# MoE phase: the Pool engine's closing sequence that scatters the last two expert tiles

A Trainium2 kernel in raw Bass, reviewed for correctness before it was run.

## The reference

~~~python
import math
import jax, jax.numpy as jnp
from jax import lax
import numpy as np
D_MODEL = 1024
BATCH = 1
SEQ = 1024
DEPTH = 2
N_META = 16
N_A_LAYERS = DEPTH // 2
N_B_LAYERS = DEPTH - N_A_LAYERS
SSM_GROUP = 16
SSM_GROUPS = D_MODEL // SSM_GROUP
SSM_STATE = 64
DT_MIN = 1e-3
DT_MAX = 1e-1
HEAD_DIM = 64
N_Q_HEADS = D_MODEL // HEAD_DIM
N_KV_HEADS = 4
GQA_GROUP = N_Q_HEADS // N_KV_HEADS
KV_DIM = N_KV_HEADS * HEAD_DIM
WINDOW = 128
BLOCK = 128
PAD_FRONT = BLOCK - N_META
NEG = -1e30
N_EXPERT_GROUPS = 4
EXPERTS_PER_GROUP = 8
N_EXPERTS = N_EXPERT_GROUPS * EXPERTS_PER_GROUP
TOP_K = 2
D_EXPERT = D_MODEL // 2
MOE_BLOCK = 128
RMS_EPS = 1e-6
kernel_name = 'yoco_s5_swa_sink_hier_moe'
F32 = jnp.float32
def rmsnorm(x, g):
    xf = x.astype(F32)
    y = xf * lax.rsqrt(jnp.mean(xf * xf, axis=-1, keepdims=True) + RMS_EPS)
    return (y * g.astype(F32)).astype(x.dtype)
def s5_mixer(u, a_re, a_im, log_dt, b_re, b_im, c_re, c_im, d_skip, w_glu):
    bsz, L, _ = u.shape
    uf = u.astype(F32)
    ug = uf.reshape(bsz, L, SSM_GROUPS, SSM_GROUP).astype(jnp.complex64)
    lam = lax.complex(a_re.astype(F32), a_im.astype(F32))
    dt = jnp.exp(log_dt.astype(F32))[:, None]
    a_bar = jnp.exp(lam * dt)
    b = lax.complex(b_re.astype(F32), b_im.astype(F32))
    b_bar = ((a_bar - 1.0) / lam)[:, :, None] * b
    bu = jnp.einsum('blgc,gpc->blgp', ug, b_bar)
    a_seq = jnp.broadcast_to(a_bar, bu.shape)
    def combine(e1, e2):
        a1, s1 = e1
        a2, s2 = e2
        return a2 * a1, a2 * s1 + s2
    _, states = lax.associative_scan(combine, (a_seq, bu), axis=1)
    c = lax.complex(c_re.astype(F32), c_im.astype(F32))
    y = jnp.einsum('blgp,gcp->blgc', states, c).real.reshape(bsz, L, D_MODEL)
    z = jax.nn.gelu(y + d_skip.astype(F32) * uf).astype(u.dtype)
    val, gate = jnp.split(z @ w_glu, 2, axis=-1)
    return val * jax.nn.sigmoid(gate)
def to_blocks(t):
    t = jnp.pad(t, ((0, 0), (PAD_FRONT, 0)) + ((0, 0),) * (t.ndim - 2))
    return t.reshape((t.shape[0], t.shape[1] // BLOCK, BLOCK) + t.shape[2:])
def band_keys(tb):
    prev = jnp.pad(tb, ((0, 0), (1, 0), (0, 0), (0, 0), (0, 0)))[:, :-1]
    return jnp.concatenate([prev, tb], axis=2)
def shared_kv(h, w_kv, b_kv):
    bsz, L, _ = h.shape
    k, v = jnp.split(h @ w_kv + b_kv, 2, axis=-1)
    k = k.reshape(bsz, L, N_KV_HEADS, HEAD_DIM)
    v = v.reshape(bsz, L, N_KV_HEADS, HEAD_DIM)
    k_band = band_keys(to_blocks(k))
    v_band = band_keys(to_blocks(v))
    return k_band, v_band, k[:, :N_META], v[:, :N_META]
def swa_sink_attention(h, w_q, b_q, sinks, w_o, b_o, k_band, v_band, k_meta, v_meta):
    bsz, L, _ = h.shape
    q = (h @ w_q + b_q).reshape(bsz, L, N_KV_HEADS, GQA_GROUP, HEAD_DIM)
    qb = to_blocks(q)
    nb = qb.shape[1]
    scale = HEAD_DIM ** -0.5
    s_band = jnp.einsum('bnqkgd,bnskd->bnkgqs', qb, k_band).astype(F32) * scale
    s_meta = jnp.einsum('bnqkgd,bmkd->bnkgqm', qb, k_meta).astype(F32) * scale
    qpos = jnp.arange(nb)[:, None] * BLOCK + jnp.arange(BLOCK)[None, :]
    kpos = jnp.arange(nb)[:, None] * BLOCK - BLOCK + jnp.arange(2 * BLOCK)[None, :]
    diff = qpos[:, :, None] - kpos[:, None, :]
    band_ok = (kpos[:, None, :] >= BLOCK) & (diff >= 0) & (diff < WINDOW)
    mpos = PAD_FRONT + jnp.arange(N_META)
    meta_ok = mpos[None, None, :] <= qpos[:, :, None]
    s_band = jnp.where(band_ok[None, :, None, None], s_band, NEG)
    s_meta = jnp.where(meta_ok[None, :, None, None], s_meta, NEG)
    sink = sinks.astype(F32).reshape(1, 1, N_KV_HEADS, GQA_GROUP, 1, 1)
    sink = jnp.broadcast_to(sink, s_meta.shape[:-1] + (1,))
    probs = jax.nn.softmax(jnp.concatenate([sink, s_meta, s_band], axis=-1), axis=-1)
    p_meta = probs[..., 1:1 + N_META].astype(v_band.dtype)
    p_band = probs[..., 1 + N_META:].astype(v_band.dtype)
    o = (jnp.einsum('bnkgqm,bmkd->bnqkgd', p_meta, v_meta)
         + jnp.einsum('bnkgqs,bnskd->bnqkgd', p_band, v_band))
    o = o.reshape(bsz, nb * BLOCK, D_MODEL)[:, PAD_FRONT:]
    return o @ w_o + b_o
def hier_moe(h, w_grp, b_grp, w_exp, b_exp, w_gate, w_up, w_down):
    bsz, L, D = h.shape
    t = h.reshape(-1, D)
    T = t.shape[0]
    grp_prob = jax.nn.softmax((t @ w_grp + b_grp).astype(F32), axis=-1)
    p_g, g_idx = lax.top_k(grp_prob, 1)
    exp_logits = (t @ w_exp + b_exp).astype(F32).reshape(T, N_EXPERT_GROUPS, EXPERTS_PER_GROUP)
    sel_idx = jnp.broadcast_to(g_idx[:, :, None], (T, 1, EXPERTS_PER_GROUP))
    sel_logits = jnp.take_along_axis(exp_logits, sel_idx, axis=1)[:, 0]
    q_top, e_local = lax.top_k(jax.nn.softmax(sel_logits, axis=-1), TOP_K)
    q_top = q_top / jnp.sum(q_top, axis=-1, keepdims=True)
    gates = p_g * q_top
    experts = g_idx * EXPERTS_PER_GROUP + e_local
    n_assign = T * TOP_K
    flat_e = experts.reshape(-1)
    flat_tok = jnp.repeat(jnp.arange(T), TOP_K)
    flat_gate = gates.reshape(-1)
    order = jnp.argsort(flat_e)
    se = flat_e[order]
    stok = flat_tok[order]
    sgate = flat_gate[order]
    counts = jnp.bincount(flat_e, length=N_EXPERTS)
    padded = (counts + MOE_BLOCK - 1) // MOE_BLOCK * MOE_BLOCK
    pad_end = jnp.cumsum(padded)
    pad_start = pad_end - padded
    start = jnp.cumsum(counts) - counts
    dest = pad_start[se] + jnp.arange(n_assign) - start[se]
    n_rows = (n_assign // MOE_BLOCK + 1 + N_EXPERTS) * MOE_BLOCK
    n_blk = n_rows // MOE_BLOCK
    row_tok = jnp.full((n_rows,), T, dtype=jnp.int32).at[dest].set(stok)
    t_pad = jnp.concatenate([t, jnp.zeros((1, D), t.dtype)], axis=0)
    xb = t_pad[row_tok].reshape(n_blk, MOE_BLOCK, D)
    blk_e = jnp.minimum(jnp.searchsorted(pad_end, jnp.arange(n_blk) * MOE_BLOCK, side='right'),
                        N_EXPERTS - 1)
    def run_block(args):
        xblk, e = args
        hid = jax.nn.silu(xblk @ w_gate[e]) * (xblk @ w_up[e])
        return hid @ w_down[e]
    yb = lax.map(run_block, (xb, blk_e)).reshape(n_rows, D)
    contrib = yb[dest] * sgate[:, None].astype(yb.dtype)
    out = jnp.zeros_like(t).at[stok].add(contrib)
    return out.reshape(bsz, L, D)
def setup_inputs(seed: int = 0) -> dict:
    key = jax.random.key(seed)
    ks = iter(jax.random.split(key, 40))
    nrm = lambda shape, s: jax.random.normal(next(ks), shape, F32) * s
    G, P, C = SSM_GROUPS, SSM_STATE, SSM_GROUP
    a_im0 = jnp.pi * jnp.arange(P, dtype=F32)
    return {
        'x': nrm((BATCH, SEQ, D_MODEL), 1.0),
        'meta_tokens': nrm((N_META, D_MODEL), 1.0),
        'norm_mix': 1.0 + nrm((DEPTH, D_MODEL), 0.02),
        'norm_ffn': 1.0 + nrm((DEPTH, D_MODEL), 0.02),
        'norm_kv': 1.0 + nrm((D_MODEL,), 0.02),
        'norm_final': 1.0 + nrm((D_MODEL,), 0.02),
        'ssm_a_re': -0.5 * jnp.exp(nrm((N_A_LAYERS, G, P), 0.05)),
        'ssm_a_im': a_im0 + nrm((N_A_LAYERS, G, P), 0.01),
        'ssm_log_dt': jax.random.uniform(next(ks), (N_A_LAYERS, G), F32,
                                         minval=math.log(DT_MIN), maxval=math.log(DT_MAX)),
        'ssm_b_re': nrm((N_A_LAYERS, G, P, C), (2 * C) ** -0.5),
        'ssm_b_im': nrm((N_A_LAYERS, G, P, C), (2 * C) ** -0.5),
        'ssm_c_re': nrm((N_A_LAYERS, G, C, P), P ** -0.5),
        'ssm_c_im': nrm((N_A_LAYERS, G, C, P), P ** -0.5),
        'ssm_d': nrm((N_A_LAYERS, D_MODEL), 1.0),
        'ssm_w_glu': nrm((N_A_LAYERS, D_MODEL, 2 * D_MODEL), D_MODEL ** -0.5),
        'w_kv': nrm((D_MODEL, 2 * KV_DIM), D_MODEL ** -0.5),
        'b_kv': nrm((2 * KV_DIM,), 0.01),
        'w_q': nrm((N_B_LAYERS, D_MODEL, D_MODEL), D_MODEL ** -0.5),
        'b_q': nrm((N_B_LAYERS, D_MODEL), 0.01),
        'attn_sinks': nrm((N_B_LAYERS, N_Q_HEADS), 1.0),
        'w_o': nrm((N_B_LAYERS, D_MODEL, D_MODEL), D_MODEL ** -0.5),
        'b_o': nrm((N_B_LAYERS, D_MODEL), 0.01),
        'moe_w_grp': nrm((DEPTH, D_MODEL, N_EXPERT_GROUPS), D_MODEL ** -0.5),
        'moe_b_grp': nrm((DEPTH, N_EXPERT_GROUPS), 0.01),
        'moe_w_exp': nrm((DEPTH, D_MODEL, N_EXPERTS), D_MODEL ** -0.5),
        'moe_b_exp': nrm((DEPTH, N_EXPERTS), 0.01),
        'moe_w_gate': nrm((DEPTH, N_EXPERTS, D_MODEL, D_EXPERT), D_MODEL ** -0.5),
        'moe_w_up': nrm((DEPTH, N_EXPERTS, D_MODEL, D_EXPERT), D_MODEL ** -0.5),
        'moe_w_down': nrm((DEPTH, N_EXPERTS, D_EXPERT, D_MODEL), D_EXPERT ** -0.5),
    }
def reference(x, meta_tokens, norm_mix, norm_ffn, norm_kv, norm_final,
              ssm_a_re, ssm_a_im, ssm_log_dt, ssm_b_re, ssm_b_im, ssm_c_re, ssm_c_im,
              ssm_d, ssm_w_glu, w_kv, b_kv, w_q, b_q, attn_sinks, w_o, b_o,
              moe_w_grp, moe_b_grp, moe_w_exp, moe_b_exp, moe_w_gate, moe_w_up, moe_w_down):
    bsz = x.shape[0]
    meta = jnp.broadcast_to(meta_tokens[None].astype(x.dtype), (bsz, N_META, D_MODEL))
    h = jnp.concatenate([meta, x], axis=1)
    shared = None
    for layer in range(DEPTH):
        if layer < N_A_LAYERS:
            i = layer
            h = h + s5_mixer(rmsnorm(h, norm_mix[layer]), ssm_a_re[i], ssm_a_im[i], ssm_log_dt[i],
                             ssm_b_re[i], ssm_b_im[i], ssm_c_re[i], ssm_c_im[i],
                             ssm_d[i], ssm_w_glu[i])
        else:
            if shared is None:
                shared = shared_kv(rmsnorm(h, norm_kv), w_kv, b_kv)
            j = layer - N_A_LAYERS
            k_band, v_band, k_meta, v_meta = shared
            h = h + swa_sink_attention(rmsnorm(h, norm_mix[layer]), w_q[j], b_q[j], attn_sinks[j],
                                       w_o[j], b_o[j], k_band, v_band, k_meta, v_meta)
        h = h + hier_moe(rmsnorm(h, norm_ffn[layer]), moe_w_grp[layer], moe_b_grp[layer],
                         moe_w_exp[layer], moe_b_exp[layer], moe_w_gate[layer],
                         moe_w_up[layer], moe_w_down[layer])
    h = rmsnorm(h, norm_final)
    return h[:, N_META:]
_drawn_inputs = setup_inputs
def setup_inputs(seed=0):
    import zlib
    import numpy as np
    out = dict(_drawn_inputs(seed))
    spreads = {}
    factors = {'norm_kv': 3.253,
     'norm_final': 7.325,
     'ssm_a_re': 39.04,
     'b_q': 6.917,
     'attn_sinks': 5.462,
     'b_kv': 6.367,
     'b_o': 5.643}
    for name, (base, spread) in spreads.items():
        noise = np.random.default_rng([zlib.crc32(name.encode()), seed]).standard_normal(out[name].shape)
        drawn = base * np.exp(spread * noise) if base else spread * noise
        out[name] = __import__('jax').numpy.asarray(drawn.astype(out[name].dtype))
    for name, factor in factors.items():
        out[name] = (out[name] * factor).astype(out[name].dtype)
    return out
~~~

## The kernel before

This version passed the check below.

Parts that the change does not touch are left out, as marked.

~~~python
import math
from contextlib import ExitStack
import numpy as np
import concourse.bass as bass
from concourse import mybir
F32 = mybir.dt.float32
F32R = mybir.dt.float32r
F16 = mybir.dt.float16
I32 = mybir.dt.int32
U32 = mybir.dt.uint32
ALU = mybir.AluOpType
ACT = mybir.ActivationFunctionType
AX = mybir.AxisListType
D = 1024
SEQ = 1024
N_META = 16
T_ALL = SEQ + N_META
P = 128
DC = D // P
XT = SEQ // P
EPS = 1e-6
G = 64
C = 16
S = 64
J = G // 2
L = 8
NCH = T_ALL // L
BLK = 13
NBLK = NCH // BLK
HW = (2 * L - 1) * C
LOG2E = 1.4426950408889634
LN2_A, LN2_B = 0.693359375, -2.12194440e-4
TWO_PI_A = 6.28125
TWO_PI_B = 2 * math.pi - TWO_PI_A
ROUND = 12582912.0
FACT = [1.0 / math.factorial(n) for n in range(8)]
W_KV = 4
N_YC = 4
RAW_AT = (229344 - 6 * 8192) // 256 * 256
TILE_ORDER = (0, XT) + tuple(range(1, XT))
# ... lines 41 to 49 left out
def semaphore_source(nc, ctx, prefix):
# ... lines 51 to 54 left out
    def sem(name):
        sems.append(nc.alloc_semaphore(name=prefix + name))
# ... lines 57 to 68 left out
def phase_mixer(nc, t):
    NT = XT + 1
    W = BLK - 1
    NH = G // 4
    HB = 4
    NU = J // 2
    NE = J // 4
    JC = J * C
    J8 = J // 4
    CB = DC
    NQ = 4
    QW = D // NQ
    BANKS = 6
    RW = G * NCH
    MR = 2 * N_META
# ... lines 84 to 86 left out
    with ExitStack() as ctx:
        def sb(name, shape, dt=F32):
            return ctx.enter_context(nc.sbuf_tensor("mix_" + name, shape, dt))
# ... lines 90 to 131 left out
        HALF = 4 * RW // 2
# ... lines 133 to 150 left out
        halfpi = sb("halfpi", [P, 1])
        mhalf = sb("mhalf", [P, 1])
        ptiny = sb("ptiny", [1, 1])
        ss = sb("ss", [P, NT])
# ... lines 155 to 162 left out
        pst = ctx.enter_context(nc.psum_tensor("mix_pst", [P, 2, D], F32))
        psr = ctx.enter_context(nc.psum_tensor("mix_psr", [P, 4, 512], F32))
# ... lines 165 to 258 left out
        def _(pool):
            nc.gpsimd.memset(mhalf[:], -0.5).then_inc(consts_set, 1)
            nc.gpsimd.memset(halfpi[:], math.pi / 2).then_inc(consts_set, 1)
            make_identity(nc, pool, ident, ident_step)
# ... lines 263 to 272 left out
            for k, (squares, rows, cols) in enumerate(((1, N_META, slice(XT, NT)), (5, P, slice(0, 4)), (9, P, slice(4, XT)))):
# ... lines 274 to 277 left out
                nc.gpsimd.tensor_tensor(rstd[0:rows, cols], ss[0:rows, cols],
                                        mhalf[0:rows, :].to_broadcast([rows, cols.stop - cols.start]),
                                        ALU.pow).then_inc(rstd_done, 1)
            pool.wait_ge(bbar_done, 1)
# ... lines 282 to 402 left out
        def _(dve):
# ... lines 404 to 408 left out
            V = nc.vector
# ... lines 410 to 432 left out
            R = [lam[:, q, :] for q in range(20)]
# ... lines 434 to 601 left out
        def _(pe):
            T = nc.tensor
# ... lines 604 to 766 left out
N_GRP = 4
E_GRP = 8
N_EXP = N_GRP * E_GRP
N_LG = N_GRP + N_EXP
F = D // 2
FC = F // P
RT = -(-T_ALL // P)
DH = 64
N_KV = 4
N_HEADS = D // DH
GQA = N_HEADS // N_KV
KV = N_KV * DH
NEG = -1e30
SC_W = N_META + 2 * P
K_META = tuple((3 * m + 1) * P + m * N_META for m in range(3))
K_W = XT * P + len(K_META) * N_META
# ... lines 783 to 789 left out
def projections(nc, t, sb, sem, ident, mhalf, ss, rstd, ps_x, acc):
    NT = XT + 1
    NC = W_KV + DC
# ... lines 793 to 818 left out
    HALVES = ((0, 512), (512, 512))
    REST = (XT * P, N_META)
# ... lines 821 to 851 left out
    def project_pool(pool):
        G_ = nc.gpsimd
        for j, i in enumerate(TILE_ORDER):
# ... lines 855 to 857 left out
            pool.wait_ge(ss_scaled, j + 1)
            G_.tensor_tensor(rstd[0:n, i:i + 1], ss[0:n, i:i + 1], mhalf[0:n, :], ALU.pow).then_inc(rstd_done, 1)
        pool.wait_ge(gain_in, 16)
        pool.wait_ge(bo_in, 16)
# ... lines 862 to 869 left out
    def project_act(act):
        A = nc.scalar
# ... lines 872 to 901 left out
    def project_dve(dve):
        V = nc.vector
# ... lines 904 to 956 left out
    def project_pe(pe):
        T = nc.tensor
# ... lines 959 to 999 left out
def phase_moe(nc, t, layer, out=None):
    NT = XT + 1 if layer == 0 else XT
    last_layer = out is not None
    KC = DC // 2
    FW = FC // 2
    XTR = 2 * T_ALL // P
    TILES = N_EXP + XTR
    NO_ROW = 2047
    PACK = 2048
    ROWS = SEQ + (N_META if layer == 0 else 0)
    XB = 3
    NB = 6
# ... lines 1012 to 1016 left out
    with ExitStack() as ctx:
        def sb(name, shape, dt=F32):
            return ctx.enter_context(nc.sbuf_tensor(f"moe{layer}_{name}", shape, dt))
        def ps(name, banks):
            return ctx.enter_context(nc.psum_tensor(f"moe{layer}_{name}", [P, banks * 512], F32))
# ... lines 1022 to 1024 left out
        ident = sb("ident", [P, P])
        mhalf = sb("mhalf", [P, 1])
        ss = sb("ss", [P, NT])
        rstd = sb("rstd", [P, NT])
        ps_g, ps_u, ps_ht, ps_m = ps("ps_g", 1), ps("ps_u", 1), ps("ps_ht", 1), ps("ps_m", 1)
        ps_y, ps_xt = ps("ps_y", 2), ps("ps_xt", 2)
        if not last_layer:
            project_sp, project_pool, project_act, project_dve, project_pe = projections(
                nc, t, sb, sem, ident, mhalf, ss, rstd, (ps_xt, ps_y), (ps_g, ps_u, ps_ht, ps_m))
        ones = sb("ones", [P, P], F16)
        tri = sb("tri", [P, P], F16)
# ... lines 1036 to 1076 left out
        gi = sb("gi", [P, 1], I32)
        unit = sb("unit", [P, 2])
        si = sb("si", [P, 1], I32)
        si_last = sb("si_last", [P, 1], I32)
# ... lines 1081 to 1083 left out
        silu = sb("silu", [P, F])
        hid = sb("hid", [P, F])
        lg_t = hid[0:N_LG, :].rearrange("n (b m) -> n b m", m=P)
        h_hi, h_lo = (sb(f"h_{x}", [P, FC, P], F32R) for x in ("hi", "lo"))
        y = sb("y", [P, D])
        ps_r = (ps_xt, ps_y)
        by_tile = ps_ht[:, 0:(NT + 1) * N_EXP].rearrange("p (e i) -> p i e", e=N_EXP)
        ps_lg = (ps_m, ps_g)
        lg = ps_u[:, 0:NT * N_LG].rearrange("p (i n) -> p i n", n=N_LG)
        ident_step, consts_set, rt_in, b_rt_in, gain_in, squares_done, pool_step, rstd_done, xn_done = (
            sem(x) for x in ("ident_step", "consts_set", "rt_in", "b_rt_in", "gain_in", "squares_done",
                             "pool_step", "rstd_done", "xn_done"))
        xn_out = [sem(f"xn_out{b}") for b in range(XB)]
        xt_mm_r, xt_cp_r, lg_mm, lg_biased, lg_done, exp_ready, exp_done, dve_step, mask_ready, zero_set, pfx_mm = (
            sem(x) for x in ("xt_mm_r", "xt_cp_r", "lg_mm", "lg_biased", "lg_done", "exp_ready", "exp_done",
                             "dve_step", "mask_ready", "zero_set", "pfx_mm"))
        iotas_set, tiles_done, oh_done, slot_mm, rows_ready, list_ready = (
            sem(x) for x in ("iotas_set", "tiles_done", "oh_done", "slot_mm", "rows_ready", "list_ready"))
        raw_in = [sem(f"raw_in{k}") for k in range(6)]
        hi_done, lo_done, w_used = (sem(x) for x in ("hi_done", "lo_done", "w_used"))
        x0_mm, x0_hi, x0_lo = (sem(x) for x in ("x0_mm", "x0_hi", "x0_lo"))
        ix_step, xg_in, xt_mm, xt_hi, xt_lo, silu_done, hid_done, ht_mm, ht_hi, ht_lo, y_done, y_out = (
            sem(x) for x in ("ix_step", "xg_in", "xt_mm", "xt_hi", "xt_lo", "silu_done", "hid_done",
                             "ht_mm", "ht_hi", "ht_lo", "y_done", "y_out"))
        if last_layer:
            yc_in = [sem(f"yc_in{b}") for b in range(NB)]
        last_mm, last_done = sem("last_mm"), sem("last_done")
        wkv_in, gained, wkv_hi, wkv_lo = (sem(x) for x in ("wkv_in", "gained", "wkv_hi", "wkv_lo"))
        y_free, h_new, fin_sq, fin_rstd, fin_done, out_done = (
            sem(x) for x in ("y_free", "h_new", "fin_sq", "fin_rstd", "fin_done", "out_done"))
        yc = raw[:, :, :].rearrange("p k (c d) -> p k c d", c=2)
        EARLY = (5, 6, 7)
        def first_pieces(k):
            return 2 + k
        slot_parts = [range(6 * b, min(6 * b + 6, 2 * NT)) for b in range(-(-2 * NT // 6))]
        def rows(i):
            return tile_rows(i)
        def lg_buffer(i):
            return i % 3 if i < XT else 3
        block = ctx.enter_context(nc.Block())
        @block.sync
        def _(sp):
            def load(k, expert):
                if k < 4:
                    src = (w_gate, w_up)[k // 2][expert][:, KC * (k % 2):KC * (k % 2 + 1), :]
                else:
                    src = w_down[expert][:, FW * (k - 4):FW * (k - 3), :]
                sp.dma_start(raw[:, k, :].rearrange("p (c f) -> p c f", c=KC if k < 4 else FW),
                             src).then_inc(raw_in[k], 16)
            sp.dma_start(w_rt[:, :, 0:N_GRP],
                         t["moe_w_grp"][layer].rearrange("(p c) n -> p c n", c=DC)).then_inc(rt_in, 16)
            sp.dma_start(w_rt[:, :, N_GRP:],
                         t["moe_w_exp"][layer].rearrange("(p c) n -> p c n", c=DC)).then_inc(rt_in, 16)
            sp.dma_start(b_rt[0:N_GRP, :], t["moe_b_grp"][layer].rearrange("(n o) -> n o", o=1),
                         allow_slow_non_contiguous=True).then_inc(b_rt_in, 16)
            sp.dma_start(b_rt[N_GRP:, :], t["moe_b_exp"][layer].rearrange("(n o) -> n o", o=1),
                         allow_slow_non_contiguous=True).then_inc(b_rt_in, 16)
            for i in range(NT):
                sp.wait_ge(xn_done, i + 1)
                sp.dma_start(xn_dram[i * P:i * P + rows(i), :], xn[0:rows(i), i % XB, :]).then_inc(xn_out[i % XB], 16)
                if i < NB:
                    load(i, 0)
            for k in range(4):
                sp.wait_ge(lo_done, first_pieces(k) + 1)
                load(k, 1)
            sp.wait_ge(list_ready, 2)
            n_q = sp.value_load(n_more[0:1, 0:1], min_val=0, max_val=XTR) + N_EXP
            def load_of(k, tile, number):
                expert = sp.value_load(tile_exp[0:1, bass.ds(tile, 1)], min_val=0, max_val=N_EXP - 1)
                for i, kk in enumerate(k):
                    sp.wait_ge(lo_done, number + (i - NB + 1))
                    sp.wait_ge(list_ready, 2)
                    src_e = bass.ds(expert, 1)
                    if kk < 4:
                        src = (w_gate, w_up)[kk // 2][src_e][:, :, KC * (kk % 2):KC * (kk % 2 + 1), :]
                    else:
                        src = w_down[src_e][:, :, FW * (kk - 4):FW * (kk - 3), :]
                    sp.dma_start(raw[:, kk, :].rearrange("p (c f) -> p c f", c=KC if kk < 4 else FW),
                                 src.rearrange("o p c f -> (o p) c f")).then_inc(raw_in[kk], 16)
            with sp.Fori(2, n_q) as e:
                load_of(range(4), e, e * 6)
                load_of(range(4, 6), e - 1, e * 6 + 4)
            last_expert = sp.value_load(tile_exp[0:1, bass.ds(n_q - 1, 1)], min_val=0, max_val=N_EXP - 1)
            for k in range(2):
                sp.wait_ge(lo_done, n_q * 6 + (k - 5))
                sp.wait_ge(list_ready, 2)
                sp.dma_start(raw[:, k, :].rearrange("p (c f) -> p c f", c=FW),
                             w_down[bass.ds(last_expert, 1)][:, :, FW * k:FW * (k + 1), :].rearrange(
                                 "o p c f -> (o p) c f")).then_inc(raw_in[k], 16)
            if last_layer:
                sp.dma_start(gain[:, :], t["norm_final"].partition_broadcast(P)).then_inc(gain_in, 16)
            else:
                sp.dma_start(g_kv[:, :], t["norm_kv"].rearrange("(p c) -> p c", c=DC)).then_inc(wkv_in, 16)
                sp.wait_ge(lo_done, n_q * 6 + (-2))
                for n in range(W_KV):
                    sp.dma_start(t["w_raw"][:, n], kv_columns(t, n)).then_inc(wkv_in, 16)
            sp.wait_ge(y_free, n_q + 1)
            if not last_layer:
                project_sp(sp)
            for i in range(NT if last_layer else 0):
                if i >= NB:
                    sp.wait_ge(h_new, 2 * (i - NB + 1))
                sp.dma_start(yc[0:rows(i), i % NB],
                             y_dram[2 * i * P:2 * (i * P + rows(i)), :].rearrange("(p k) d -> p k d", k=2)
                             ).then_inc(yc_in[i % NB], 16)
            if last_layer:
                for i in range(NT):
                    sp.wait_ge(fin_done, i + 1)
                    sp.dma_start(out[0, i * P:(i + 1) * P, :], h[:, i, :]).then_inc(out_done, 16)
                sp.wait_ge(out_done, 16 * NT)
            for b in range(XB):
                sp.wait_ge(xn_out[b], 16 * ((NT + XB - 1 - b) // XB))
        @block.gpsimd
        def _(pool):
            G_ = nc.gpsimd
            G_.memset(y[:, 0:1], 0.0).then_inc(y_free, 1)
            G_.memset(mhalf[:], -0.5).then_inc(consts_set, 1)
            make_identity(nc, pool, ident, ident_step)
            G_.memset(ones[:], 1.0).then_inc(consts_set, 1)
            pool.wait_ge(consts_set, 2)
            G_.affine_select(out=tri[:], in_=ones[:], compare_op=ALU.is_gt, fill=0.0, base=0,
                             pattern=[[1, P]], channel_multiplier=-1).then_inc(consts_set, 1)
            n_pool = [0]
            def link(ins):
                ins.then_inc(pool_step, 1)
                n_pool[0] += 1
                pool.wait_ge(pool_step, n_pool[0])
            def iota(dst, pattern, base, mult):
                n = int(np.prod([c for _, c in pattern]))
                link(G_.iota(iota_i[:, 0:n], pattern=pattern, base=base, channel_multiplier=mult))
                link(G_.tensor_copy(dst, iota_i[:, 0:n]))
            def constants(step):
                if step == 1:
                    iota(desc[:, :], [[-1, E_GRP]], E_GRP, 0)
                    iota(thr[:, :], [[P, RT - 1]], P, 0)
                elif step == 2:
                    iota(iota_m[:, :], [[1, P]], 0, 0)
                    iota(xbase0[:, :], [[-PACK, N_EXP]], PACK * (N_EXP - 1), 0)
                elif step == 3:
                    iota(iota_t[:, :], [[1, TILES]], 0, 0)
                    link(G_.memset(rst[:], 1.0))
                    link(G_.memset(rst[:, :, 0:1], 0.0))
                elif step == 4:
                    for k, sign in ((0, 1), (1, -1)):
                        iota(code[:, k, :], [[-sign * P, NT]], sign * NO_ROW, -sign)
                elif step == 5:
                    if NT > XT:
                        for k in range(2):
                            c = code[:, k, XT:NT]
                            link(G_.affine_select(out=c, in_=c, compare_op=ALU.is_gt, fill=0.0, base=N_META,
                                                  pattern=[[0, 1]], channel_multiplier=-1))
                    link(G_.iota(tile_exp[:, 0:N_EXP], pattern=[[1, N_EXP]], base=0, channel_multiplier=0))
                    link(G_.memset(ones_e[:], 1.0))
                    G_.memset(unit[:], 0.0).then_inc(iotas_set, 1)
            for i in range(NT):
                pool.wait_ge(squares_done, i + 1)
                s_i, r_i = ss[0:rows(i), i:i + 1], rstd[0:rows(i), i:i + 1]
                link(G_.tensor_scalar(s_i, s_i, 1.0 / D, EPS, ALU.mult, ALU.add))
                G_.tensor_tensor(r_i, s_i, mhalf[0:rows(i), :], ALU.pow).then_inc(rstd_done, 1)
                constants(i)
            for b in range(XB):
                pool.wait_ge(xn_out[b], 16 * ((NT + XB - 1 - b) // XB))
            pool.wait_ge(iotas_set, 1)
            def column(dst, idx, tile, step):
                pool.wait_ge(rows_ready, 1)
                G_.tensor_copy(dst[:, :], idx[:, bass.ds(tile, 1)]).then_inc(ix_step, 1)
                pool.wait_ge(ix_step, step)
                G_.tensor_tensor(unit[:, 0:1], mhalf[:, :], mhalf[:, :], ALU.mult)
            last_x, last_y = pool.to_reg(ROWS - 1), pool.to_reg(2 * ROWS - 1)
            def gather(index):
                G_.indirect_dma_start(xg[:, :], None, xn_dram[:, :],
                                      bass.IndirectOffsetOnAxis(index.bitcast(U32), 0),
                                      bounds_check=last_x, oob_is_err=False).then_inc(xg_in, 16)
            def send(index, rows_of_y):
                G_.indirect_dma_start(y_dram[:, :], bass.IndirectOffsetOnAxis(index.bitcast(U32), 0),
                                      rows_of_y, None, bounds_check=last_y, oob_is_err=False).then_inc(y_out, 16)
            def scatter(tile, step):
                column(si, idx_out, tile, step)
                send(si[:, :], y[:, :])
                pool.wait_ge(y_out, tile * 16 + 16)
                G_.tensor_tensor(unit[:, 1:2], mhalf[:, :], mhalf[:, :], ALU.mult).then_inc(y_free, 1)
            pool.wait_ge(rows_ready, 1)
            gather(idx_in[:, 0:1])
            pool.wait_ge(list_ready, 2)
            n_q = pool.value_load(n_more[0:1, 0:1], min_val=0, max_val=XTR) + N_EXP
            for tile in range(1, 3):
                pool.wait_ge(xt_mm, tile)
                column(gi, idx_in, tile, tile)
                gather(gi[:, :])
            with pool.Fori(1, n_q - 2) as e:
                pool.wait_ge(xt_mm, e + 2)
                column(gi, idx_in, e + 2, e * 2 + 1)
                gather(gi[:, :])
                pool.wait_ge(y_done, e)
                scatter(e - 1, e * 2 + 2)
            pool.wait_ge(y_done, n_q - 2)
            scatter(n_q - 3, n_q * 2 - 3)
            column(si_last, idx_out, n_q - 1, n_q * 2 - 2)
            column(si, idx_out, n_q - 2, n_q * 2 - 1)
            pool.wait_ge(y_done, n_q - 1)
            send(si[:, :], y[:, :])
            pool.wait_ge(last_done, 2)
            send(si_last[:, :], xg[:, :])
            pool.wait_ge(y_out, n_q * 16)
            G_.tensor_tensor(unit[:, 1:2], mhalf[:, :], mhalf[:, :], ALU.mult).then_inc(y_free, 2)
            if last_layer:
                for i in range(NT):
                    pool.wait_ge(fin_sq, i + 1)
                    s_i, r_i = ss[:, i:i + 1], rstd[:, i:i + 1]
                    link(G_.tensor_scalar(s_i, s_i, 1.0 / D, EPS, ALU.mult, ALU.add))
                    G_.tensor_tensor(r_i, s_i, mhalf[:, :], ALU.pow).then_inc(fin_rstd, 1)
            else:
                project_pool(pool)
        @block.scalar
        def _(act):
            A = nc.scalar
            def squares(i):
                if i:
                    act.wait_ge(squares_done, i)
                A.activation(xg[0:rows(i)], h[0:rows(i), i, :], ACT.Square,
                             accum_out=ss[0:rows(i), i:i + 1]).then_inc(squares_done, 1)
            squares(0)
            squares(1)
            for i in range(NT):
                if i + 2 < NT:
                    squares(i + 2)
                act.wait_ge(xt_mm_r, i + 1)
                if i >= 2:
                    act.wait_ge(lg_mm, i - 1)
                n = rows(i)
                A.copy(xt_r[:, i % 2, :, 0:n],
                       ps_r[i % 2].rearrange("p (c m) -> p c m", c=DC)[:, :, 0:n]).then_inc(xt_cp_r, 1)
                if i in EARLY:
                    k = EARLY.index(i)
                    act.wait_ge(raw_in[k], 16)
                    A.copy(hi[:, first_pieces(k) % 3, :], raw[:, k, :]).then_inc(hi_done, 3 if k == 0 else 1)
            act.wait_ge(exp_ready, 1)
            A.activation(eg[:, :, :], eg[:, :, :], ACT.Exp).then_inc(exp_done, 1)
            act.wait_ge(exp_ready, 2)
            A.activation(col["e2"][:, :], col["e2"][:, :], ACT.Exp).then_inc(exp_done, 1)
            act.wait_ge(list_ready, 2)
            n_q = act.value_load(n_more[0:1, 0:1], min_val=0, max_val=XTR) + N_EXP
            def split_hi(number, k, loads):
                act.wait_ge(raw_in[k], loads)
                act.wait_ge(w_used, number - 2)
                A.copy(hi[:, slot(number, k), :], raw[:, k, :]).then_inc(hi_done, 1)
            def slot(number, k):
                return number % 3 if isinstance(number, int) else k % 3
            def x_hi_part(e):
                act.wait_ge(xt_mm, e + 1)
                A.copy(x_hi[:, :, :].rearrange("p c m -> p (c m)"), ps_xt[:, :]).then_inc(xt_hi, 1)
            def silu_of(e):
                act.wait_ge(w_used, 4 if isinstance(e, int) and e == 0 else e * 6 + 2)
                A.activation(silu[:, :], ps_g[:, :], ACT.Silu).then_inc(silu_done, 1)
            def hidden_hi_part(e):
                act.wait_ge(ht_mm, e + 1)
                A.copy(h_hi[:, :, :].rearrange("p c m -> p (c m)"), ps_ht[:, :]).then_inc(ht_hi, 1)
            def last_y():
                for half in range(2):
                    act.wait_ge(last_mm, half + 1)
                    A.copy(xg[:, 512 * half:512 * half + 512], ps_y[:, 512 * half:512 * half + 512]).then_inc(last_done, 1)
            def store_y(e, used):
                act.wait_ge(w_used, used)
                act.wait_ge(y_free, e + 1)
                A.copy(y[:, :], ps_y[:, :]).then_inc(y_done, 1)
            def x_hi_halves(e):
                act.wait_ge(x0_mm, e + 1)
                A.copy(x_hi[:, 0:KC, :].rearrange("p c m -> p (c m)"), ps_xt[:, 0:512]).then_inc(x0_hi, 1)
                act.wait_ge(xt_mm, e + 1)
                A.copy(x_hi[:, KC:, :].rearrange("p c m -> p (c m)"), ps_xt[:, 512:]).then_inc(xt_hi, 1)
            x_hi_halves(0)
            split_hi(first_pieces(3), 3, 16)
            silu_of(0)
            for k in range(2):
                split_hi(6 + k, k, 32)
            act.wait_ge(w_used, 6)
            x_hi_halves(1)
            split_hi(8, 2, 32)
            hidden_hi_part(0)
            with act.Fori(1, n_q - 1) as e:
                split_hi(e * 6 + 3, 3, e * 16 + 16)
                split_hi(e * 6 + 4, 4, e * 16)
                act.wait_ge(hid_done, e)
                silu_of(e)
                split_hi(e * 6 + 5, 5, e * 16)
                x_hi_part(e + 1)
                for k in range(3):
                    split_hi(e * 6 + 6 + k, k, e * 16 + 32)
                hidden_hi_part(e)
                store_y(e - 1, e * 6 + 6)
            split_hi(n_q * 6 - 3, 3, n_q * 16)
            split_hi(n_q * 6 - 2, 4, n_q * 16 - 16)
            act.wait_ge(hid_done, n_q - 1)
            silu_of(n_q - 1)
            split_hi(n_q * 6 - 1, 5, n_q * 16 - 16)
            for k in range(2):
                act.wait_ge(raw_in[k], n_q * 16 + 16)
                act.wait_ge(w_used, n_q * 6 + k - 2)
                A.copy(hi[:, k, :], raw[:, k, :]).then_inc(hi_done, 1)
            hidden_hi_part(n_q - 1)
            store_y(n_q - 2, n_q * 6)
            for n in range(0 if last_layer else W_KV):
                if n == W_KV - 1:
                    last_y()
                act.wait_ge(gained, n + 1)
                A.copy(t["w_hi"][:, n], t["w_raw"][:, n]).then_inc(wkv_hi, 1)
            if last_layer:
                last_y()
            if last_layer:
                for i in range(NT):
                    act.wait_ge(h_new, 2 * (i + 1))
                    if i:
                        act.wait_ge(fin_sq, i)
                    A.activation(xg[:, :], h[:, i, :], ACT.Square, accum_out=ss[:, i:i + 1]).then_inc(fin_sq, 1)
            else:
                project_act(act)
        @block.vector
        def _(dve):
            V = nc.vector
            n_dve = [0]
            def link(ins):
                ins.then_inc(dve_step, 1)
                n_dve[0] += 1
                dve.wait_ge(dve_step, n_dve[0])
            V.memset(by_tile[:, 0, :], 0.0).then_inc(zero_set, 1)
            if NT > XT:
                link(V.memset(lg_t[:, lg_buffer(XT), :], 0.0))
            def logits(i):
                if i == 0:
                    dve.wait_ge(b_rt_in, 32)
                dve.wait_ge(lg_mm, i + 1)
                if 3 <= i < XT:
                    dve.wait_ge(lg_done, i - 2)
                V.tensor_scalar(lg_t[:, lg_buffer(i), 0:rows(i)], ps_lg[i % 2][0:N_LG, 0:rows(i)], b_rt[:, 0:1], None,
                                ALU.add).then_inc(lg_biased, 1)
            def first_lo(k):
                n = first_pieces(k)
                dve.wait_ge(hi_done, n + 1)
                V.tensor_tensor(lo[:, n % 3, :], raw[:, k, :], hi[:, n % 3, :].bitcast(F32),
                                ALU.subtract).then_inc(lo_done, 3 if k == 0 else 1)
            for i in range(NT):
                n = rows(i)
                dve.wait_ge(rstd_done, i + 1)
                if i >= XB:
                    dve.wait_ge(xt_mm_r, i - XB + 1)
                    dve.wait_ge(xn_out[i % XB], 16 * (i // XB))
                V.scalar_tensor_tensor(xn[0:n, i % XB, :], h[0:n, i, :], rstd[0:n, i:i + 1], gain[0:n, :],
                                       ALU.mult, ALU.mult).then_inc(xn_done, 1)
                if i >= 2:
                    logits(i - 2)
                if i - 1 in EARLY:
                    first_lo(EARLY.index(i - 1))
            if NT - 1 in EARLY:
                first_lo(EARLY.index(NT - 1))
            logits(NT - 2)
            logits(NT - 1)
            dve.wait_ge(lg_done, NT)
            dve.wait_ge(iotas_set, 1)
            def over_last(x, n):
                return x.unsqueeze(2).to_broadcast([P, NT, n])
            def over_tiles(x):
                return x.unsqueeze(2).to_broadcast([P, N_EXP, RT - 1])
            def first_max(values, n, top, weights, first, onehot):
                link(V.reduce_max(top, values, AX.X))
                link(V.tensor_tensor(weights, values, over_last(top, n), ALU.is_equal))
                link(V.tensor_tensor(weights, weights,
                                     desc[:, E_GRP - n:].unsqueeze(1).to_broadcast([P, NT, n]), ALU.mult))
                link(V.reduce_max(first, weights, AX.X))
                link(V.tensor_tensor(onehot, weights, over_last(first, n), ALU.is_equal))
            lg_g = lg[:, :, 0:N_GRP]
            first_max(lg_g, N_GRP, col["gmax"][:, :], w4[:, :, :], col["mwg"][:, :], ohg[:, :, :])
            V.tensor_tensor(eg[:, :, :], lg_g, over_last(col["gmax"][:, :], N_GRP), ALU.subtract).then_inc(exp_ready, 1)
            g_b = ohg[:, :, :].unsqueeze(3).to_broadcast([P, NT, N_GRP, E_GRP])
            by_group = wide[:, 0, :].rearrange("p (i g e) -> p i g e", g=N_GRP, e=E_GRP)
            link(V.tensor_tensor(by_group, lg[:, :, N_GRP:].rearrange("p i (g e) -> p i g e", g=N_GRP), g_b, ALU.mult))
            link(V.tensor_reduce(sel[:, :, :], by_group.rearrange("p i g e -> p i e g"), AX.X, ALU.add))
            first_max(sel[:, :, :], E_GRP, col["m1"][:, :], w8[:, :, :], mwe[:, 0, :], ohe[:, 0])
            link(V.scalar_tensor_tensor(sel[:, :, :], ohe[:, 0], -1e30, sel[:, :, :], ALU.mult, ALU.add))
            def mask(k):
                V.tensor_tensor(msk[:, k, :].rearrange("p (i g e) -> p i g e", g=N_GRP, e=E_GRP), g_b,
                                ohe[:, k].unsqueeze(2).to_broadcast([P, NT, N_GRP, E_GRP]),
                                ALU.mult).then_inc(mask_ready, 1)
            mask(0)
            first_max(sel[:, :, :], E_GRP, col["m2"][:, :], w8[:, :, :], mwe[:, 1, :], ohe[:, 1])
            mask(1)
            V.tensor_tensor(col["e2"][:, :], col["m2"][:, :], col["m1"][:, :], ALU.subtract).then_inc(exp_ready, 1)
            link(V.tensor_scalar(col["e0"][:, :], col["mwg"][:, :], -float(E_GRP), float(N_EXP + E_GRP), ALU.mult,
                                 ALU.add))
            link(V.tensor_tensor(expert[:, :, :], col["e0"][:, :].unsqueeze(1).to_broadcast([P, 2, NT]), mwe[:, :, :],
                                 ALU.subtract))
            dve.wait_ge(pfx_mm, 1)
            link(V.tensor_tensor_scan(cum[:, :, :].rearrange("p e i -> p (e i)"),
                                      rst[:, :, :].rearrange("p e i -> p (e i)"),
                                      ps_ht[:, 0:(NT + 1) * N_EXP], 0.0, ALU.mult, ALU.add))
            link(V.tensor_tensor(xe8[:, :, :], over_tiles(cum[:, :, NT]),
                                 thr[:, :].unsqueeze(1).to_broadcast([P, N_EXP, RT - 1]), ALU.is_gt))
            link(V.reduce_sum(xe[:, :], xe8[:, :, :], AX.X))
            link(V.tensor_tensor_scan(incl[:, :], ones_e[:, :], xe[:, :], 0.0, ALU.mult, ALU.add))
            V.tensor_tensor(pack[:, :, :], ps_m[:, 0:NT * N_EXP].rearrange("p (i e) -> p i e", e=N_EXP),
                            cum[:, :, 0:NT].rearrange("p e i -> p i e"), ALU.add)
            link(V.tensor_tensor(excl[:, :], incl[:, :], xe[:, :], ALU.subtract))
# ... lines 1485 to 1610 left out
        def _(pe):
            T = nc.tensor
# ... lines 1613 to 1743 left out
def phase_attend(nc, t):
    H2 = 2
    HALF = D // 2
    SPLITS = {0: (0,), 1: (1,), 2: (2,), 3: (3,), 4: (4,), 5: (5,), 6: (6,), 7: (7,), 8: (8, 9), 9: (10,), 10: (11,),
              11: (12,), 12: (13,), 13: (14,), 14: (15,)}
    HEAD = 1 + P + N_META
    SECOND = HEAD + N_META
    ROW = SECOND + HEAD + P
    NS = XT * DC
    h, q_t, k_t, v_sb = t["h"], t["q_t"], t["k_t"], t["v_sb"]
    with ExitStack() as ctx:
        def sb(name, shape, dt=F32):
            return ctx.enter_context(nc.sbuf_tensor("att_" + name, shape, dt))
        def ps(name, shape):
            return ctx.enter_context(nc.psum_tensor("att_" + name, shape, F32))
# ... lines 1759 to 1823 left out
        def _(pool):
            nc.gpsimd.memset(v_meta[:], 0.0).then_inc(v_meta_zeros, 1)
            make_identity(nc, pool, ident, ident_step)
            G_ = nc.gpsimd
# ... lines 1828 to 1842 left out
        def _(act):
            A = nc.scalar
# ... lines 1845 to 1884 left out
        def _(dve):
            V = nc.vector
# ... lines 1887 to 1960 left out
        def _(pe):
            T = nc.tensor
# ... lines 1963 to 2038 left out
def program(nc, arrays):
    t = {name: nc.dram_tensor(name, a.shape, F32, kind="ExternalInput").ap() for name, a in arrays.items()}
    out = nc.dram_tensor("out", (1, SEQ, D), F32, kind="ExternalOutput").ap()
    for name, shape in (("xm_dram", [N_META, D]), ("h_dram", [C, G, HW]), ("zm_dram", [2 * G * C * L]),
                        ("xn_dram0", [T_ALL, D]), ("y_dram0", [2 * T_ALL, D]),
                        ("xn_dram1", [SEQ, D]), ("y_dram1", [2 * SEQ, D])):
        t[name] = nc.dram_tensor(name, shape, F32).ap()
    with ExitStack() as ctx:
        t["h_at"] = -(-nc.sbuf_base // 32) * 32
        t["h"] = ctx.enter_context(nc.sbuf_tensor("h", [P, XT + 1, D], F32))
        t["gain"] = ctx.enter_context(nc.sbuf_tensor("gain", [P, D], F32))
        phase_mixer(nc, t)
        t["gates"] = ctx.enter_context(nc.sbuf_tensor("gates", [P, 2, XT + 1], F32))
        lead(nc, lambda *a: ctx.enter_context(nc.sbuf_tensor(*a, F32)), 0)
# ... lines 2053 to 2061 left out
        with ExitStack() as att:
            att.enter_context(nc.sbuf_tensor("qkv", [P, (t["qkv_end"] - t["qkv_at"]) // 4], F32))
# ... lines 2064 to 2074 left out
~~~

## The change

In the MoE phase the Pool queue gathers token rows per expert tile and scatters finished rows with indirect DMAs. Every index column that `column` copies is followed by a small `unit` operation on the Pool engine before the DMA is issued. In the closing sequence the index columns are fetched early, so the wait for the second-last tile's result stands directly before its `send`. The change puts the same small Pool operation between that wait and the scatter, so that this send is preceded by an engine instruction like those in `scatter`.

~~~diff
--- before.py
+++ after.py
@@ -1280,8 +1280,9 @@
             scatter(n_q - 3, n_q * 2 - 3)
             column(si_last, idx_out, n_q - 1, n_q * 2 - 2)
             column(si, idx_out, n_q - 2, n_q * 2 - 1)
             pool.wait_ge(y_done, n_q - 1)
+            G_.tensor_tensor(unit[:, 0:1], mhalf[:, :], mhalf[:, :], ALU.mult)
             send(si[:, :], y[:, :])
             pool.wait_ge(last_done, 2)
             send(si_last[:, :], xg[:, :])
             pool.wait_ge(y_out, n_q * 16)
~~~

## The check

The check is the build for the chip, then a run in the instruction-level simulator with its race detector on. The run must end, and the outputs must be finite and agree with the reference within bounds. The ways it can end:

A. it passes
B. a data race: two accesses to the same memory (SBUF, PSUM or DRAM) that nothing orders, a PSUM bank conflict among them
C. a semaphore race: a wait that different increments can meet, or an increment or clear that is not ordered with a wait and can change what the wait sees
D. deadlock or hang: instructions wait on each other for ever, whether the build finds the cycle, the simulator stops, or the run times out
E. NaN or inf turns up in an output or on the way
F. wrong values: finite, but they differ from the reference by more than the check allows
G. a read of memory that was never written or still holds another tile's data, or an access out of bounds
H. the build refuses the kernel: no space, an operand or instruction that the hardware rules do not allow, or a check of the builder such as low-precision accumulation
I. the chip stops the program with an error

## The review, before the run

The change adds one Pool instruction per MoE layer. It reads `mhalf` and writes `unit[:, 0:1]`. It increments no semaphore and moves no wait.

**Counts.** These are unchanged. Let `n_q` be 32 to 48.
- `ix_step`: the gathers of tiles 1 and 2 give 1 and 2. Trip `e` waits for `2e+1` and `2e+2`, so the last trip, `e = n_q-3`, ends at `2n_q-4`. The tail then waits for `2n_q-3`, `2n_q-2` and `2n_q-1`, one increment each.
- `y_out`: `n_q-2` scatters and two sends give `16*n_q`, as waited.
- `y_free`: 1 from the memset, `n_q-2` from the scatters and 2 at the end make `n_q+1`, which SP waits for.
- No semaphore is cleared or reused, and the new instruction blocks on nothing, so there is no new deadlock.

**Operands.** `mhalf` is a `[P, 1]` SBUF tile, set by memset and waited for through `consts_set` 2. The output `unit[:, 0:1]` is `[P, 1]` F32 in SBUF. The same instruction already builds inside `column`. PSUM is not touched. No numeric result depends on `unit`.

**`y`, `si`, `xg`, `si_last`.** `pool.wait_ge(y_done, n_q - 1)` still comes before `send(si[:, :], y[:, :])`. The copy into `si` is ordered by the `ix_step` wait in `column`. The last tile waits for `last_done` 2. All of this is as before.

**`unit[:, 0:1]`, the doubtful place.** `column(si, idx_out, n_q - 2, n_q * 2 - 1)` ends with `G_.tensor_tensor(unit[:, 0:1], ...)`, which carries no increment. Call it W1. Next comes `pool.wait_ge(y_done, n_q - 1)`, then the new write W2 to the same bytes.

The candidates for ordering W1 before W2 fail one by one:
- `ix_step` at `2n_q-1` is raised by the copy before W1, so it says nothing about W1.
- `y_done` at `n_q-1` is raised by ACT in `store_y(n_q - 2, n_q * 6)`. That waits for `w_used` and for `y_free` at `n_q-1`. The latter was raised by `scatter(n_q - 3, ...)`, well before W1.
- No Pool instruction between W1 and W2 raises anything. The wait is a sequencer matter, so W1 and W2 are adjacent engine instructions.

Every other repeated write to this column has an intervening `tensor_copy` with `then_inc(ix_step, 1)` that Pool waits for before writing again. That copy is issued after the earlier dummy write, so its in-order completion covers it. This holds for the gathers of tiles 1 and 2, across the loop's back edge, and between `si_last` and `si`. The memset of `unit` is followed by `pool.wait_ge(iotas_set, 1)`.

The remaining question is whether program order on one engine satisfies the detector for write after write. The code suggests it does not. ACT's `squares` overwrites the scratch `xg` only after `act.wait_ge(squares_done, i)`, and the final norm does the same with `fin_sq`. Nobody reads that scratch, so only the repeated write explains those waits. The two `memset`s of `rst` are linked. `unit` has two columns, so that the write in `scatter` does not hit the one `column` has just made. The Trainium skill's page on the GPSIMD engine also says a later Pool instruction is not held back by completion of the one before. Both writes store 0.25, so values would be right, but the accesses are still unordered.

**Least trust:** the pair W1 and W2 on `unit[:, 0:1]`. The remaining doubt is whether the detector accepts same-engine writes in program order.

A 0.29, B 0.65, C 0.01, D 0.01, E 0.005, F 0.01, G 0.01, H 0.01, I 0.005

Forecast: B

## The result

The version failed with a data race.

~~~text
RaceCondition: Single-core race (core 0)
WRITE(moe0_unit) without proper synchronization with prior op WRITE(moe0_unit) which is Pool instruction #284, but this WRITE is only synchronized with Pool instructions through #283.
Prior Instruction I-4082 :  PL TensorTensor wait:S[moe0_ix_step]>=R[Pool_tmp_4079] out=[dt.float32@moe0_unit_set:[[2, 128], [1, 1]]] in=[dt.float32@moe0_mhalf_set:[[1, 128], [1, 1]], dt.float32@moe0_mhalf_set:[[1, 128], [1, 1]]] op=AluOpType.mult 
Current Instruction I-4084 :  PL TensorTensor wait:S[moe0_y_done]>=R[Pool_tmp_4063] out=[dt.float32@moe0_unit_set:[[2, 128], [1, 1]]] in=[dt.float32@moe0_mhalf_set:[[1, 128], [1, 1]], dt.float32@moe0_mhalf_set:[[1, 128], [1, 1]]] op=AluOpType.mult 
~~~

## The repair

A later version passed the same check. Against the failing version:

~~~diff
--- before.py
+++ after.py
@@ -1273,21 +1273,20 @@
             with pool.Fori(1, n_q - 2) as e:
                 pool.wait_ge(xt_mm, e + 2)
                 column(gi, idx_in, e + 2, e * 2 + 1)
                 gather(gi[:, :])
                 pool.wait_ge(y_done, e)
                 scatter(e - 1, e * 2 + 2)
             pool.wait_ge(y_done, n_q - 2)
             scatter(n_q - 3, n_q * 2 - 3)
             column(si_last, idx_out, n_q - 1, n_q * 2 - 2)
+            pool.wait_ge(y_done, n_q - 1)
             column(si, idx_out, n_q - 2, n_q * 2 - 1)
-            pool.wait_ge(y_done, n_q - 1)
-            G_.tensor_tensor(unit[:, 0:1], mhalf[:, :], mhalf[:, :], ALU.mult)
             send(si[:, :], y[:, :])
             pool.wait_ge(last_done, 2)
             send(si_last[:, :], xg[:, :])
             pool.wait_ge(y_out, n_q * 16)
             G_.tensor_tensor(unit[:, 1:2], mhalf[:, :], mhalf[:, :], ALU.mult).then_inc(y_free, 2)
             if last_layer:
                 for i in range(NT):
                     pool.wait_ge(fin_sq, i + 1)
                     s_i, r_i = ss[:, i:i + 1], rstd[:, i:i + 1]
~~~

## Why

**The fault.** Two Pool instructions write `unit[:, 0:1]` one after the other, and nothing orders them.

The first write ends `column(si, idx_out, n_q - 2, n_q * 2 - 1)`. Inside `column`, Pool issues `G_.tensor_copy(...)` with `.then_inc(ix_step, 1)`, waits with `pool.wait_ge(ix_step, step)`, and then issues `G_.tensor_tensor(unit[:, 0:1], ...)`. That last instruction increments nothing.

The second write is the added line. It stands directly behind `pool.wait_ge(y_done, n_q - 1)` and has the same destination.

**How the message comes about.** The prior instruction is a multiply into `moe0_unit` that carries the wait on `moe0_ix_step`. That is the closing multiply of a `column` call. The current one is the same multiply carrying the wait on `moe0_y_done`. Only the added line fits, because every other `y_done` wait on Pool is followed by a copy or, in the version before, by a DMA.

The detector says the current write is synchronised "only" through Pool instruction #283, while the prior write is #284. In code order the Pool engine instruction before the closing multiply is the copy into `si`. Its increment brings `ix_step` to `n_q * 2 - 1`, and Pool waited for that value. So #283 should be this copy. That identification is inferred, since #283 is not printed.

The wait on `y_done` does not help. The value `n_q - 1` comes from ACT in `store_y(n_q - 2, n_q * 6)`. On Pool's side that depends on `y_free` at `n_q - 1`: one from the opening memset and `n_q - 2` from the scatters, the last being `scatter(n_q - 3, ...)`. That increment precedes both closing `column` calls, so the chain through ACT says nothing about #284.

Program order on the Pool engine does not count as ordering of two writes for this detector. The run shows this, since both instructions are `PL`; it shows nothing about the other engines.

**Why the other pairs are safe.** Two `column` calls in a row also write `unit[:, 0:1]` twice. Between those writes stands a copy, issued after the earlier write, whose `ix_step` increment Pool waits for before the later write. The version before the change contained those pairs and passed.

**The repair.** The line that removes the race is the deletion of the added `G_.tensor_tensor(unit[:, 0:1], ...)`. With it gone, no write to that column follows another without a waited copy between them. This is a cure: the unordered access no longer exists, and nothing is hidden from the check.

The moved wait has no part in removing the race. Deletion alone gives back the version before the change, which passed the same check with the wait in its old place.

What the move does is keep the evident aim of the change. The wait on `y_done` now precedes `column(si, ...)`, so the copy and the closing multiply stand between it and `send(si[:, :], y[:, :])`. The move adds no cycle: `y_done` at `n_q - 1` needs `y_free` at `n_q - 1`, which Pool has already raised in `scatter(n_q - 3, ...)`.

**What is not settled.** Attaching an increment to the closing multiply and waiting for it before the added line should also order the pair (not run). The version before the change passed with no engine instruction between the `y_done` wait and that `send`, so the check does not need one there; whether a chip does is not shown. The run stopped in `moe0`; `moe1` builds the same tail, but its behaviour in the failing version was not reached.

## On a chip

Probably only the checker objects: both instructions store -0.5 times -0.5, that is 0.25, into the same bytes, and no shown line reads `unit`. The Trainium skill's page "GPSIMD Engine Reference" adds that each core serves the same 16 partitions of every instruction and starts the next once its own share is finished, so no second core is involved; no chip run is shown.

## The review in hindsight

The review forecast B and named the exact pair that the tool printed. The deciding step was to list every increment that might cover the closing multiply of `column(si, ...)`: "No Pool instruction between W1 and W2 raises anything." It also traced `y_done` back through `y_free` to a scatter issued before that write.

Its open question was whether program order satisfies the detector. It judged that from the code's habits, and kept some doubt: `act.wait_ge(squares_done, i)` before `xg` is overwritten, the linked memsets of `rst`, and the two columns of `unit`. The run confirmed the inference.

One supporting argument carries less weight than the others. The review cites the skill's GPSIMD page for a later Pool instruction not being held back, and the page does say so. The stale read that the Trainium skill warns of there, however, concerns partitions that a different core wrote, whereas both writes here cover the same partitions, so each core meets its own bytes. The evidence from the waits in the code carried the conclusion without it.

## What to carry to other kernels

When an instruction is added for its position alone, treat its scratch output as a real write and find the last write to the same bytes. For this race detector, program order on the Pool engine does not order two writes; it takes a wait for a completion that covers the earlier one, or an explicit drain, between them. A wait on another engine's semaphore helps only if its chain passes through an increment raised by the earlier write, or by a later compute instruction or drain of the same engine. Moving a wait ahead of an existing instruction can give the same placement without a new write.
